# A change to a kernel

A Trainium2 kernel in raw Bass. Each change is traced through the code before it is run; then its result is given, and at the end why.

## The inputs

From the reference program:

~~~python
D_MODEL = 1024
BATCH = 1
SEQ = 256
DEPTH = 2
D_MIX = D_MODEL
D_CONV = D_MIX // 4
D_POOL = D_MIX // 4
D_ATTN = D_MIX // 2
N_HEADS = 4
HEAD_DIM = D_ATTN // (2 * N_HEADS)
V_DIM = 2 * HEAD_DIM
CONV_WIDTH = 31
POOL_WINDOWS = (2, 4, 8, 16)
N_POOL_GROUPS = len(POOL_WINDOWS)
POOL_GROUP_DIM = D_POOL // N_POOL_GROUPS
D_FF = 256 * ((8 * D_MODEL // 3 + 255) // 256)
D_IN = 2 * D_CONV + D_POOL + 3 * D_ATTN
Q_BLOCK = 128
NORM_EPS = 1e-6
GRID_W = 64
CTX_LEN = 256
N_EVEN = (DEPTH + 1) // 2
N_ODD = DEPTH // 2
EPS = 1e-6
FOURIER_GROUPS = 4
FOURIER_GROUP_DIM = 128
FOURIER_WIDTH = FOURIER_GROUPS * FOURIER_GROUP_DIM
CONV_GROUPS = 4
CONV_WIDTH_2 = 512
CONV_K = 3
EVEN_IN = FOURIER_WIDTH + 3 * CONV_WIDTH_2
EVEN_OUT = FOURIER_WIDTH + CONV_WIDTH_2
N_HEADS_2 = 16
N_KV_HEADS = 4
GQA_GROUP = N_HEADS_2 // N_KV_HEADS
HEAD_DIM_2 = 64
Q_DIM = N_HEADS_2 * HEAD_DIM_2
KV_DIM = N_KV_HEADS * HEAD_DIM_2
QKV_OUT = Q_DIM + 2 * KV_DIM
WINDOW = 128
ATT_BLOCK = 128
def setup_inputs(seed=0):
    out = dict(first_inputs(seed))
    for name, value in second_inputs(seed + 1).items():
        if name != "x":
            out[name + "_2"] = value
    return out
def setup_inputs(seed=0):
    import zlib
    import numpy as np
    out = dict(_drawn_inputs(seed))
    spreads = {}
    factors = {'ffn1_norm': 2.698,
     'conv_dw_bias': 2.738,
     'conv_ln_gain': 4.008,
     'conv_ln_bias': 4.471,
     'q_norm': 3.2,
     'k_norm': 3.308,
     'attn_subln': 3.243,
     'ffn2_norm': 3.976,
     'ctx_2': 2.675,
     'b_mod_2': 2.793,
     'norm_mix_g_2': 4.798,
     'norm_ffn_g_2': 12.941,
     'q_norm_g_2': 45.084,
     'k_norm_g_2': 51.369,
     'sink_logit_2': 8.0,
     'b_router_g_2': 34.945,
     'b_router_e_2': 50.732}
    for name, (base, spread) in spreads.items():
        noise = np.random.default_rng([zlib.crc32(name.encode()), seed]).standard_normal(out[name].shape)
        drawn = base * np.exp(spread * noise) if base else spread * noise
        out[name] = __import__('jax').numpy.asarray(drawn.astype(out[name].dtype))
    for name, factor in factors.items():
        out[name] = (out[name] * factor).astype(out[name].dtype)
    return out
~~~

## The kernel

This version passes the check below. Parts that the changes do not touch are left out, as marked.

~~~python
from contextlib import ExitStack
import concourse.bass as bass
import numpy as np
from concourse import mybir
ALU = mybir.AluOpType
ACT = mybir.ActivationFunctionType
X = mybir.AxisListType.X
F32 = mybir.dt.float32
F32R = mybir.dt.float32r
U32 = mybir.dt.uint32
I32 = mybir.dt.int32
P = 128
D = 1024
KD = D // P
SEQ = 256
DEPTH = 2
# ... lines 17 to 20 left out
BANK = 512
# ... lines 22 to 35 left out
EXPERTS = 32
# ... lines 37 to 40 left out
TILES = (4, 2)
BLK = 64
EXTRA = (16, 8)
BLOCKS = tuple(EXPERTS + e for e in EXTRA)
# ... lines 45 to 56 left out
def const_table():
    cols, at = [], {}
    def put(name, a):
        a = np.asarray(a, np.float32).reshape(P, -1)
        at[name] = (sum(c.shape[1] for c in cols), a.shape[1])
        cols.append(a)
    i = np.arange(P)
# ... lines 64 to 70 stand in the diff
    t = np.arange(SEQ)
    freq = (np.float32(10000.0) ** (-np.arange(16, dtype=np.float32) / np.float32(16))).astype(np.float32)
    pos = np.stack([t // 64, t % 64], -1).astype(np.float32)
    ang = (pos[:, :, None] * freq).astype(np.float32).astype(np.float64)
    for name, f in (("cos", np.cos), ("sin", np.sin)):
        put(name, f(ang).reshape(2, P, 32).transpose(1, 0, 2))
# ... lines 77 to 79 left out
    put("dft_l", np.concatenate([np.cos(w) * s, np.sin(w) * s], 1).reshape(2, P, 2 * SEQ).transpose(1, 0, 2))
    dist = np.abs(t[:, None] - t[None, :])
    put("window", np.where(dist <= 128, 0.0, -BIG).reshape(2, P, SEQ).transpose(1, 0, 2))
    put("ndist", (-dist).reshape(2, P, SEQ).transpose(1, 0, 2))
# ... lines 84 to 88 left out
    put("band", band.reshape(4, 2, P, SEQ).transpose(2, 1, 0, 3))
    return np.ascontiguousarray(np.concatenate(cols, 1)), at
def build(nc, A, out):
    G0 = panel_plan()
    _, CA = const_table()
    lam_init = [0.8 - 0.6 * float(np.exp(-0.3 * l)) for l in range(DEPTH)]
# ... lines 95 to 101 stand in the diff
            return ctx.enter_context(nc.sbuf_tensor(name, shape, dt))
        def sem(name):
            return ctx.enter_context(nc.semaphore(name))
        raw = sb("raw", [P, RAW, KD * PC])
        w_hi = sb("w_hi", [P, SPLIT, KD * PC], F32R)
        w_lo = sb("w_lo", [P, SPLIT, KD * PC], F32R)
        t_hi = sb("t_hi", [P, T_COLS], F32R)
        t_lo = sb("t_lo", [P, T_COLS], F32R)
        xres = sb("x_rows", [P, 4, D])
        W = sb("work", [P, R3 + 6144])
        K = sb("consts", [P, CA["resident"][1]])
        ones = sb("ones", [P, P])
        ones_c = sb("ones_over_256", [P, P])
        early = sb("mod_sums_then_router_w", [P, MOD_Q])
        router_w = early[:, 0:DEPTH * KD * NLOG].rearrange("p (l k n) -> p l k n", l=DEPTH, k=KD)
        router_b = sb("router_b", [P, DEPTH, NLOG])
        rows2 = sb("rows2", [P, 2 * HD + HEADS2])
        conv2_w = sb("conv2_w", [P, 4, 3])
        extra_used = sb("extra_blocks", [1, 8], I32)
        eps = sb("eps", [P, 1])
        ss = sb("sum_squares", [P, 64])
        std = sb("std", [P, 64])
# ... lines 124 to 133 stand in the diff
        def k(name):
            a, n = CA[name]
            return K[:, a:a + n]
        def w(a, n):
# ... lines 138 to 140 left out
        def gain(n):
            return w(R3 + 1024 if n < 7 else R1 + 1024 if n == 7 else R1 + 2048, D)
# ... lines 143 to 167 left out
        cols1 = sb("cols1", [P, DEPTH, 2 * CONV_W + 8])
        lam = sb("lam", [P, 8])
        m1 = sb("row_stats", [P, 2, 8])
# ... lines 171 to 200 left out
        ysb = w(R1 + 1024, 1024).rearrange("p (b n) -> p b n", b=2)
        yg = [w(a, 2048).rearrange("p (c n) -> p c n", c=2) for a in (R0, R0 + 2048, R1, R2)]
# ... lines 203 to 231 left out
        r_sl = r(2544, 2, 4)
# ... lines 233 to 238 left out
        r_blk = r(2816, 8, 48)
        r_onehot = r(256, 8, BLK)
# ... lines 241 to 245 left out
        expert_done = sem("expert_panel_done")
# ... lines 247 to 338 left out
        xg_landed = [[sem(f"gathered_{m}_{i}") for i in range(2)] for m in range(DEPTH)]
# ... lines 340 to 345 left out
        y_copied = sem("expert_out_copied")
        y_stored = [sem(f"expert_out_stored_{i}") for i in range(2)]
        ex_landed = [sem(f"extra_raw_landed_{m}") for m in range(DEPTH)]
        ex_gathered = [sem(f"extra_gathered_{m}") for m in range(DEPTH)]
# ... lines 350 to 355 left out
        ex_act = [sem(f"extra_activated_{m}") for m in range(DEPTH)]
        ex_done = [sem(f"extra_block_done_{m}") for m in range(DEPTH)]
        ex_y = [sem(f"extra_out_copied_{m}") for m in range(DEPTH)]
# ... lines 359 to 365 stand in the diff
        TILE0 = [sum(NORMS[:n]) for n in range(13)]
        BANK0 = [2 * t for t in TILE0]
        gain_src = []
        for l in range(DEPTH):
            gain_src += [A["ffn1_norm"][l], A["mix_norm"][l], A["ffn2_norm"][l], A["post_norm"][l]]
        for l in range(DEPTH):
            gain_src += [A["norm_mix_g_2"][l], A["norm_ffn_g_2"][l]]
# ... lines 373 to 378 left out
        MAIN = 6 * EXPERTS
# ... lines 380 to 399 left out
        def _(sp):
            def load(p, j, src, down=False):
                if j in (G0["odd"], G0["odd"] + 1, G0["odd"] + 2, G0["odd"] + 3):
                    sp.wait_ge(expert_done, MAIN - 6 + j - G0["odd"] + 1)
                elif j >= RAW:
                    sp.wait_ge(w_ready, p - RAW + 1)
                dst, landed_in, _ = raw_slot(j)
                sp.dma_start(dst.rearrange("p (k n) -> p k n", k=2 if down else KD), src).then_inc(landed_in, 16)
            def cols(wt, c0):
                return wt.rearrange("(k p) n -> p k n", p=P)[:, :, bass.ds(c0, PC)]
            def rows(wt, k0):
                return wt.rearrange("(k p) n -> p k n", p=P)[:, bass.ds(k0, 2), :]
            sp.dma_start(xres[:, 0:2, :], A["x"][0].rearrange("(t p) d -> p t d", p=P)).then_inc(x_landed, 16)
            def mod_load(f, kk):
                l, c0 = divmod(f * MOD_COLS, 6 * D)
                sp.wait_ge(mod_free, KD * f + kk + 1)
                sp.dma_start(mod_raw, A["w_mod_2"][l][bass.ds(kk * P, P), c0:c0 + MOD_COLS]).then_inc(mod_landed, 16)
            def ffn(f, wg, wu, wd):
# ... lines 418 to 425 left out
                if f % 2:
                    sp.wait_ge(x_ready, 2 * f)
                with sp.Fori(0, 2) as i:
# ... lines 429 to 437 left out
            for l in range(DEPTH):
                ffn(2 * l, A["ffn1_w_gate"][l], A["ffn1_w_up"][l], A["ffn1_w_down"][l])
                panels(f"in{l}", A["w_in"][l], range(0, 9 * PC, PC))
                panels(f"out{l}", A["w_out"][l], range(0, 4 * PC, PC))
                ffn(2 * l + 1, A["ffn2_w_gate"][l], A["ffn2_w_up"][l], A["ffn2_w_down"][l])
            def moe(m):
                w1, w3 = (A[n][m].rearrange("e (p k) n -> p e (k n)", k=KD) for n in ("w1_2", "w3_2"))
                w2 = A["w2_2"][m].rearrange("e (p c) n -> p e (c n)", c=4)
                def part(wt, e, h):
                    return wt[:, bass.ds(e, 1), h * 2048:(h + 1) * 2048]
                def expert_load(y, x, src):
                    sp.wait_ge(expert_done, MAIN * m + y - RAW_UP + 1)
                    sp.dma_start(expert_raw(m, x).rearrange("p (a n) -> p a n", a=1), src).then_inc(expert_landed[x], 16)
                def first_load(x, src):
                    if x < RAW:
                        sp.wait_ge(w_ready, SPLIT_PANELS[m] + x - RAW + 1)
                    else:
                        sp.wait_ge(row_ready, TILE0[10 + 2 * m])
                    sp.dma_start(expert_raw(m, x).rearrange("p (a n) -> p a n", a=1), src).then_inc(expert_landed[x], 16)
# ... lines 457 to 469 left out
                with sp.Fori(2, EXPERTS) as e:
# ... lines 471 to 473 left out
                def extra_loads(e):
                    for j in range(4):
                        sp.dma_start(expert_raw(m, j).rearrange("p (a n) -> p a n", a=1),
                                     part((w1, w3)[j % 2], e, j // 2)).then_inc(ex_landed[m], 16)
                    for h in range(2):
# ... lines 479 to 485 stand in the diff
                    with sp.Fori(1, EXTRA[m]) as i:
                        e = sp.value_load(extra_id[0:1, bass.ds(i, 1)], min_val=0, max_val=EXPERTS - 1)
                        sp.wait_ge(ex_done[m], i)
                        extra_loads(e)
                    sp.wait_ge(ex_done[m], EXTRA[m])
                    sp.drain()
                with sp.Else():
                    sp.drain()
            panels("even", A["w_in_even_2"][0], range(0, 8 * PC, PC))
            panels("even_out", A["w_out_even_2"][0], range(0, 4 * PC, PC))
            moe(0)
            panels("odd", A["w_qkv_2"][0], range(0, 6 * PC, PC))
            panels("odd_out", A["w_o_2"][0], range(0, 4 * PC, PC))
            moe(1)
        @block.tensor
        def _(pe):
            def product(dst, a, b, start, stop):
                pe.matmul(dst, a[0], b[0], start=start, stop=False)
                pe.matmul(dst, a[0], b[1], start=False, stop=False)
                return pe.matmul(dst, a[1], b[0], start=False, stop=stop)
# ... lines 506 to 523 left out
            def mod_product(f, u, kk, bank):
                pe.wait_ge(act_ready, FF_UNITS * f + u)
                pe.wait_ge(mod_landed, 16 * (KD * f + kk) + 16)
                for a, n in ((0, BANK), (BANK, MOD_Q - BANK)):
                    for q in range(4):
                        mm = pe.matmul(ps[32 * q:32 * q + 32, bank + a // BANK, 0:n], cond[:, kk, :],
                                       mod_raw[:, q * MOD_Q + a:q * MOD_Q + a + n], start=True, stop=True)
                mm.then_inc(mod_free, 1)
            def ffn(f, n):
# ... lines 533 to 535 left out
                def gate_up(u, j, par, mk=None):
                    for half in range(2):
                        if half and mk is not None:
                            mod_product(f, u, mk, 6 - 2 * par)
                        p = p0 + (3 * u - 1 if j else 0) + half
                        pe.wait_ge(w_ready, p + 1)
                        wt = hi3(slot(p0 + j + half))
                        for c in range(2):
                            for kk in range(KD):
                                mm = product(ps[:, 4 + 2 * par + c, half * PC:(half + 1) * PC],
# ... lines 546 to 548 left out
                def ffn_down(u, p, j, par, start=False, stop=False):
# ... lines 550 to 552 left out
                    for c in range(2):
                        for t in range(2):
                            for half in range(2):
                                mm = product(ps[:, 2 * t + half, :], T(AT + (2 * par + c) * 256 + t * P, P),
                                             at(wt, slice(None), c, slice(half * BANK, (half + 1) * BANK)),
# ... lines 558 to 571 left out
            def mix1(l):
# ... lines 573 to 587 left out
                for half in range(2):
                    rows_product(p + 3 + half, hT, 2, lambda t: ps[:, 3 + t, half * 256:half * 256 + 256])
                for half in range(2):
                    rows_product(p + 5 + half, hT, 2, lambda t: ps[:, 5 + t, half * 256:half * 256 + 256])
# ... lines 592 to 608 left out
                for half in range(2):
                    rows_product(p + 7 + half, hT, 2, lambda t: ps[:, (7, 0)[t], half * 256:half * 256 + 256])
# ... lines 611 to 615 left out
                for i, src in enumerate((qn, kn)):
                    pe.wait_ge(qkn_ready, 2 * l + i + 1)
                    for t in range(2):
                        for h in range(4):
                            mm = pe.transpose(ps[:, 3 + 2 * i + t, h * P:(h + 1) * P],
                                              src[:, t * 512 + h * P:t * 512 + (h + 1) * P], ident)
# ... lines 622 to 692 left out
            def even():
# ... lines 694 to 696 left out
                for half in range(2):
                    rows_product(p + half, hT4, 4, lambda t: ps[:, t, half * 256:half * 256 + 256])
                def chans(pp, b0):
                    pe.wait_ge(w_ready, pp + 1)
                    for c in range(2):
                        for kk in range(KD):
                            mm = product(ps[:, b0 + c, :], at(hi3(slot(pp)), slice(None), kk, slice(c * P, (c + 1) * P)),
# ... lines 704 to 740 left out
            def moe(m):
                nt, n = TILES[m], 9 + 2 * m
                nb, b0 = BLOCKS[m], EXPERTS * m
# ... lines 744 to 757 left out
                    for u in range(min(t + 1, nt)):
                        mm = pe.matmul(ps[:, 1, t * 32:(t + 1) * 32], tri if u == t else ones[:, :], r_mem[:, u, :],
                                       start=u == 0, stop=u == min(t, nt - 1))
# ... lines 761 to 767 stand in the diff
                    rows = xg[0:BLK, par, :].rearrange("s (p k) -> s k p", k=KD)
                    for kk in range(KD):
                        mm = pe.transpose(ps[:, par, kk * BLK:(kk + 1) * BLK], rows[:, kk, :], ident[0:BLK, 0:BLK])
                    return mm
                def up_half(par, h, w1, w3):
                    for j in range(4):
                        kk = 4 * h + j
                        first = pe.matmul(ps[0:BLK, 2 + par, :], xT[:, par, kk * BLK:(kk + 1) * BLK],
                                          w1[:, j * BANK:(j + 1) * BANK], start=kk == 0, stop=kk == KD - 1)
                        mm = pe.matmul(ps[BLK:P, 2 + par, :], xT[:, par, kk * BLK:(kk + 1) * BLK],
                                       w3[:, j * BANK:(j + 1) * BANK], start=kk == 0, stop=kk == KD - 1)
                    return first, mm
# ... lines 780 to 784 left out
                def down_half(par, h, w2):
                    for j in range(2):
                        c = 2 * h + j
                        for half in range(2):
                            mm = pe.matmul(ps[BLK * half:BLK * half + BLK, 6 + par, :], am[:, par, c * BLK:(c + 1) * BLK],
                                           w2[:, j * D + half * BANK:j * D + (half + 1) * BANK], start=c == 0, stop=c == 3)
                    return mm
                def turn_rows(b, par):
                    if isinstance(b, int):
                        pe.wait_ge(xg_landed[m][par], 8 * (b - par) + 16)
# ... lines 795 to 797 left out
                def up_of(b, par, y):
                    pe.wait_ge(xT_ready, b0 + b + 1)
                    for h in range(2):
                        if h and not isinstance(b, int):
                            pe.wait_ge(xg_landed[m][1 - par], 8 * (b + par) + 16)
# ... lines 803 to 806 left out
                        first, mm = up_half(par, h, expert_raw(m, x1), expert_raw(m, x3))
                        first.then_inc(expert_done, 1)
                        mm.then_inc(expert_done, 1)
                def down_of(b, par, y, fresh=False):
                    pe.wait_ge(mact_ready, b0 + b + 1)
                    if not fresh:
                        pe.wait_ge(y_copied, b0 + b - 1)
                    for h in range(2):
                        x = down_slot(y, h)
                        pe.wait_ge(expert_landed[x], count(EXPERTS - 1 if y == EXPERTS - 1 else b + 1))
                        down_half(par, h, expert_raw(m, x)).then_inc(expert_done, 1)
                def turn_up(b, par):
                    pe.wait_ge(gu_ready, b0 + b + 1)
                    turn_gu(par).then_inc(gt_ready, 1)
                def block_of(b, par, last=False, fresh=False):
                    up_of(b, par, None)
                    if not last:
                        turn_rows(b + 1, 1 - par)
                    down_of(b - 1, 1 - par, None, fresh)
                    turn_up(b, par)
# ... lines 827 to 830 left out
                block_of(1, 1, fresh=m == 0)
                block_of(2, 0, fresh=m == 0)
                block_of(3, 1)
                with pe.Fori(2, EXPERTS // 2 - 1) as i:
                    for v in range(2):
                        block_of(2 * i + v, v)
# ... lines 837 to 843 stand in the diff
                        pe.wait_ge(ex_gathered[m], 16 * i + 16)
                        rows = xg[0:BLK, 0, :].rearrange("s (p k) -> s k p", k=KD)
                        for kk in range(KD):
                            mm = pe.matmul(ps[:, 0, kk * BLK:(kk + 1) * BLK], rows[:, kk, :], ident[0:BLK, 0:BLK],
# ... lines 848 to 860 left out
                        pe.wait_ge(ex_y[m], i + 1)
# ... lines 862 to 926 left out
        def _(act):
            def load(dst, src, s):
                act.dma_start(dst, src).then_inc(s, 16)
            def consts(name):
                a, n = CA[name]
                return A["consts"][:, a:a + n]
            def split(p, j=None, i12=0):
                j = p if j is None else j
                src, landed_in, count = raw_slot(j)
# ... lines 936 to 938 left out
                act.copy(slot(j)[0], src).then_inc(w_hi_ready, 1)
# ... lines 940 to 942 left out
            load(cond[:, :, 0:2], A["cond_cols"], cond_landed)
            load(w(R3 + 2048, 512), consts("ndist"), const_landed)
            load(xres[:, 2:4, :].rearrange("p a b -> p (a b)"), consts("band"), const_landed)
            load(w(R3 + 2560, 1024), A["rows1"].partition_broadcast(P), const_landed)
            act.wait_ge(ones_ready, 1)
            for half in range(2):
                load(pool_bd[64 * half:64 * half + 64, :, :, 64 * half:64 * half + 64].rearrange("p l c n -> p (l c) n"),
                     A["pool_w"].rearrange("l (c h) i o -> h i (l c) o", h=2)[half], const_landed)
            load(cols1[:, :, :], A["cols1"], const_landed)
            load(router_b[:, :, :].rearrange("p l n -> p (l n)"), A["router_b"].partition_broadcast(P), const_landed)
            load(rows2[:, :], A["rows2"].partition_broadcast(P), const_landed)
            load(conv2_w[:, :, :], A["conv2_cols"], const_landed)
# ... lines 955 to 958 left out
            def norm(n, mid=None):
# ... lines 960 to 965 left out
                for t in range(nt // 2, nt):
                    act.activation(hrow[:, t, :], xres[:, t, :], ACT.Square, scale=D ** -0.5, accum_out=ss[:, t:t + 1])
# ... lines 968 to 974 left out
                for j in range(2 * NORMS[n]):
                    act.wait_ge(tr_ready, BANK0[n] + j + 1)
                    act.copy(t_hi[:, j * BANK:(j + 1) * BANK], ps[:, j, :]).then_inc(hT_hi, 1)
                if n < 7:
                    load(gain(n + 1), gain_src[n + 1].partition_broadcast(P), gain_landed)
            def ffn(f):
# ... lines 981 to 990 left out
                with act.Fori(0, 2) as i:
# ... lines 992 to 997 left out
            def mix1(l):
# ... lines 999 to 1011 left out
                act.activation(sqt, psf[:, 3 * BANK:5 * BANK], ACT.Square).then_inc(sq_ready, 1)
# ... lines 1013 to 1017 left out
                act.activation(sqt, psf[:, 5 * BANK:7 * BANK], ACT.Square).then_inc(sq_ready, 1)
# ... lines 1019 to 1087 left out
            def load_taps(l):
                for c in range(2):
                    load(tapw[c].rearrange("p q j m -> p (q j m)"), A["tap_blocks"][l, c], taps_landed)
            load_taps(0)
            def spread_rows(l, v, dst, streams, landed_in):
                for s in streams:
                    a = (6 * l + v) * D
                    load(dst[:, s, :], mod_dram[s, a:a + D].partition_broadcast(P), landed_in)
            def norm_rows(n):
                l, v = divmod(n - 8, 2)
                streams = (0, 1)[:NORMS[n] // 2]
                load(gain(n), gain_src[n].partition_broadcast(P), modb_landed)
                spread_rows(l, 3 * v + 1, sc_rows, streams, modb_landed)
# ... lines 1101 to 1108 stand in the diff
                norm(4 * l + 2, mid=G0[f"ffn{2 * l + 1}"] + 1)
                if l == 1:
                    act.wait_ge(mod_stored, 64 * 2)
                    load(xres[:, 2:4, :], A["ctx_2"][0].rearrange("(t p) d -> p t d", p=P), x_landed)
# ... lines 1113 to 1150 left out
            def moe(m):
                nt, n = TILES[m], 9 + 2 * m
                b0 = EXPERTS * m
                streams = (0, 1)[:nt // 2]
                act.wait_ge(router_landed, 16)
                for h, half in enumerate((t_hi, t_lo)):
                    a = act.copy(half[:, T_ROUTER:T_ROUTER + 8 * NLOG].rearrange("p (k s n) -> p k s n", k=4, s=2)[:, :, 0, :],
# ... lines 1158 to 1168 left out
                def rows_T(b, par):
                    act.wait_ge(xgt_ready, b0 + b + 1)
                    act.copy(xT[:, par, :], ps[:, par, :]).then_inc(xT_ready, 1)
                def up_copy(b, par):
                    act.wait_ge(expert_done, MAIN * m + (6 * b + 2 if not isinstance(b, int) or b else 4))
                    act.copy(gusb[:, par, :], ps[:, 2 + par, :]).then_inc(gu_ready, 1)
                def gate_half(par):
                    return ps[:, 4 + par, :].rearrange("p (c s n) -> p c s n", c=4, s=2)[:, :, 0, :]
                def tanh(b, par):
# ... lines 1178 to 1208 stand in the diff
                        act.copy(xT[:, 0, :], ps[:, 0, :]).then_inc(ex_xT[m], 1)
                        act.wait_ge(ex_up[m], i + 1)
                        act.copy(gusb[:, 0, :], ps[:, 2, :]).then_inc(ex_gu[m], 1)
# ... lines 1212 to 1231 stand in the diff
                p = G0["odd"]
                act.wait_ge(x_ready, 10)
                spread_rows(1, 2, g_rows, (0,), gate_landed)
# ... lines 1235 to 1241 left out
                act.activation(sq2, psf[:, 0:4 * BANK], ACT.Square).then_inc(sq_ready, 1)
# ... lines 1243 to 1279 left out
                for b in range(4):
                    act.copy(t_hi[:, b * BANK:(b + 1) * BANK], ps[:, 4 + b, :]).then_inc(ao_hi, 1)
# ... lines 1282 to 1291 left out
        def _(dve):
            def spread(v, shape):
                return v.unsqueeze(len(shape) - 1).to_broadcast(shape)
            def rest(dst, src, hi):
                return dve.tensor_tensor(dst, src, hi.bitcast(F32), ALU.subtract)
# ... lines 1297 to 1309 left out
            def silu_times(dst, tanh, g, u):
                dve.scalar_tensor_tensor(tanh, tanh, 1.0, g, ALU.add, ALU.mult)
                dve.drain()
                return dve.scalar_tensor_tensor(dst, tanh, 0.5, u, ALU.mult, ALU.mult)
# ... lines 1314 to 1330 left out
            def norm(n, nt, modulated=False, rows_out=True):
                for t in range(nt // 2):
                    dve.tensor_tensor_reduce(hrow[:, t, :], xres[:, t, :], xres[:, t, :], 1 / D, 0.0,
# ... lines 1334 to 1342 left out
                for t in range(nt):
                    dst = hrow[:, t, :] if rows_out else xres[:, t, :]
                    if modulated:
                        dve.scalar_tensor_tensor(dst, xres[:, t, :], rs[:, t:t + 1], sc_rows[:, t // 2, :], ALU.mult, ALU.mult)
                        dve.drain()
                        dve.tensor_tensor(dst, dst, sh_rows[:, t // 2, :], ALU.add).then_inc(row_ready, 1)
                    else:
                        h = dve.scalar_tensor_tensor(dst, xres[:, t, :], rs[:, t:t + 1], gain(n), ALU.mult, ALU.mult)
                        if rows_out:
                            h.then_inc(row_ready, 1)
                if not rows_out:
                    dve.drain().then_inc(x_ready, 1)
            def hT_rest(n, mid=None):
                if mid is not None:
                    split(mid)
                for j in range(2 * NORMS[n]):
                    dve.wait_ge(hT_hi, BANK0[n] + j + 1)
                    a = slice(j * BANK, (j + 1) * BANK)
                    rest(t_lo[:, a], ps[:, j, :], t_hi[:, a]).then_inc(hT_lo, 1)
            def residual(last_panel, scale):
                dve.wait_ge(panel_done, last_panel)
                for t in range(2):
                    dve.scalar_tensor_tensor(xres[:, t, :], psf[:, 2 * t * BANK:(2 * t + 2) * BANK], scale,
                                             xres[:, t, :], ALU.mult, ALU.add)
                dve.drain().then_inc(x_ready, 1)
            def ffn(f):
                p0 = G0[f"ffn{f}"]
                def mod_add(kk, bank):
                    dve.wait_ge(mod_free, KD * f + kk + 2)
                    dve.tensor_tensor(early[:, :], early[:, :], psf[:, bank * BANK:bank * BANK + MOD_Q],
# ... lines 1373 to 1391 left out
                with dve.Fori(0, 2) as i:
# ... lines 1393 to 1398 left out
            def head_norm(src, dst, nh, gain_row, scale, count, mid):
# ... lines 1400 to 1404 left out
                d3 = dst.rearrange("p (h n) -> p h n", n=HD)
                dve.tensor_tensor(d3, src.rearrange("p (h n) -> p h n", n=HD), spread(rs[:, 0:nh], [P, nh, HD]), ALU.mult)
# ... lines 1407 to 1409 left out
            def mix1(l):
# ... lines 1411 to 1425 left out
                head_norm(psf[:, 3 * BANK:5 * BANK], qn, 16, r1[:, 0:HD], HD ** -0.5, 2 * l + 1, p + 8)
                split(p + 9)
                dve.drain()
                head_norm(psf[:, 5 * BANK:7 * BANK], kn, 16, r1[:, HD:2 * HD], 1.0, 2 * l + 2, p + 10)
# ... lines 1430 to 1511 left out
            for l in range(DEPTH):
# ... lines 1513 to 1521 left out
                norm(4 * l + 3, 2, rows_out=False)
            def gated_residual(last_panel, nt, gate_rows):
                dve.wait_ge(gate_landed, gate_rows)
                dve.wait_ge(panel_done, last_panel)
                for t in range(nt):
                    dve.tensor_tensor(prod, psf[:, 2 * t * BANK:(2 * t + 2) * BANK], g_rows[:, t // 2, :], ALU.mult)
# ... lines 1528 to 1573 left out
            def first_max(v, nt, width, mx, eq, cand, oh):
# ... lines 1575 to 1577 left out
                dve.tensor_tensor(eq, v, spread(mx, [P, nt, width]), ALU.is_equal)
# ... lines 1579 to 1583 left out
                dve.tensor_tensor(oh, cand, spread(r_s[:, 15, 0:nt], [P, nt, width]), ALU.is_equal)
                dve.drain()
            def moe(m):
                nt, n, nb, b0, nx = TILES[m], 9 + 2 * m, BLOCKS[m], EXPERTS * m, EXTRA[m]
                dve.wait_ge(router_hi, m + 1)
                for h, half in enumerate((t_hi, t_lo)):
                    v = half[:, T_ROUTER:T_ROUTER + 8 * NLOG].rearrange("p (k s n) -> p k s n", k=4, s=2)
# ... lines 1591 to 1637 left out
                dve.scalar_tensor_tensor(more, iota[:, 1:2 * nt].unsqueeze(1).to_broadcast([P, EXPERTS, 2 * nt - 1]), float(BLK),
# ... lines 1639 to 1644 left out
                src, dst = r_t1, r_xs
                for sh in (1, 2, 4, 8, 16):
                    dve.tensor_copy(dst[:, 0:sh], src[:, 0:sh])
                    dve.tensor_tensor(dst[:, sh:], src[:, sh:], src[:, 0:EXPERTS - sh], ALU.add)
                    dve.drain()
                    src, dst = dst, src
                incl = src
                excl = dst
                dve.tensor_tensor(excl, incl, r_nx, ALU.subtract)
# ... lines 1654 to 1656 left out
                dve.tensor_scalar(r_shift, r_shift, float(EXPERTS - 1), float(BLK), ALU.add, ALU.mult)
# ... lines 1658 to 1660 left out
                dve.scalar_tensor_tensor(sl, pos, float(BLK), bc(r_shift), ALU.is_ge, ALU.mult)
# ... lines 1662 to 1664 left out
                dve.scalar_tensor_tensor(sl, bc(iota[:, 0:32]), float(BLK), sl, ALU.mult, ALU.add)
                dve.drain()
                for kk, oh in enumerate((oh1, oh2)):
                    dve.tensor_tensor(cand, oh, sl, ALU.mult)
                    dve.drain()
                    dve.tensor_reduce(r_sl[:, kk, 0:nt], cand, X, ALU.add)
# ... lines 1671 to 1677 stand in the diff
                    dve.tensor_scalar(r_ini[:, kk, 0:nt], r_sli[:, kk, 0:nt], BLK - 1, None, ALU.bitwise_and)
                dve.drain()
                for kk in range(2):
                    dve.tensor_copy(r_blkf[:, kk, 0:nt], r_blki[:, kk, 0:nt])
                    dve.tensor_copy(r_inf[:, kk, 0:nt], r_ini[:, kk, 0:nt])
                dve.drain()
                for kk in range(2):
                    for t in range(nt):
# ... lines 1686 to 1692 stand in the diff
                bx = lambda v: v.unsqueeze(1).to_broadcast([P, nx, EXPERTS])
                dve.tensor_tensor(ex, ix, bx(excl), ALU.is_ge)
                dve.tensor_tensor(ex2, ix, bx(incl), ALU.is_lt)
                dve.drain()
                dve.tensor_tensor(ex, ex, ex2, ALU.mult)
                dve.drain()
                dve.tensor_tensor(ex, ex, bx(iota[:, 0:32]), ALU.mult)
                dve.drain()
# ... lines 1701 to 1709 stand in the diff
                    return v[:, :, 0, :], v[:, :, 1, :]
                def activate(par):
                    g, u = gate_up(par)
                    q = lambda v: v[:, par, :].rearrange("p (c n) -> p c n", c=4)
                    return silu_times(q(am), q(sgm), g, u)
                def act_rows(b, par):
                    dve.wait_ge(mtanh_ready, b0 + b + 1)
                    activate(par).then_inc(mact_ready, 1)
# ... lines 1718 to 1724 stand in the diff
                    act_rows(b, par)
                act_rows(0, 0)
                block_of(1, 1, fresh=m == 0)
                block_of(2, 0, fresh=m == 0)
                block_of(3, 1)
                with dve.Fori(2, EXPERTS // 2) as i:
# ... lines 1731 to 1745 stand in the diff
                if m == 0:
                    split(G0["odd"])
                    split(G0["odd"] + 1)
                dve.wait_ge(gate_landed, GATE[2 * m + 1])
                for t in range(nt):
                    y1, y2 = yg[t][:, 0, :], yg[t][:, 1, :]
# ... lines 1752 to 1779 left out
            def odd():
# ... lines 1781 to 1844 left out
                for b in range(4):
                    dve.wait_ge(ao_hi, 4 + b + 1)
                    a = slice(b * BANK, (b + 1) * BANK)
# ... lines 1848 to 1854 left out
        @block.gpsimd
        def _(pool):
            def moe(m):
# ... lines 1858 to 1893 stand in the diff
                    for q in range(4):
                        pool.dma_start(zrep[32 * sh:32 * sh + 32, :, q, :],
                                       zpad[32 * q:32 * q + 32, :, sh:sh + ZW]).then_inc(zrep_landed, 16)
            def mod_bias(f):
                l, c0 = divmod(f * MOD_COLS, 6 * D)
                for q in range(4):
                    pool.dma_start(early[32 * q:32 * q + 2, :],
                                   A["b_mod_2"][l, c0 + q * MOD_Q:c0 + (q + 1) * MOD_Q].partition_broadcast(2)
# ... lines 1902 to 1919 left out
            pool.dma_start(router_w, A["router_w"]).then_inc(router_landed, 16)
            moe(0)
            moe(1)
INPUTS = ["x", "ffn1_norm", "ffn1_w_gate", "ffn1_w_up", "ffn1_w_down", "mix_norm", "w_in", "pool_w", "w_out",
          "ffn2_norm", "ffn2_w_gate", "ffn2_w_up", "ffn2_w_down", "post_norm", "ctx_2", "w_mod_2", "b_mod_2",
          "norm_mix_g_2", "norm_ffn_g_2", "w_in_even_2", "w_out_even_2", "w_qkv_2", "w_o_2", "w1_2", "w3_2", "w2_2"]
def kernel(**inputs):
# ... lines 1927 to 1929 left out
    I = {n: np.asarray(v) for n, v in inputs.items()}
# ... lines 1931 to 1934 left out
    a["cols1"] = np.ascontiguousarray(np.concatenate(
        [taps, cols(I["conv_dw_bias"]), cols(I["conv_ln_gain"]), cols(I["conv_ln_bias"]), cols(I["pool_scale"])],
        axis=2).transpose(1, 0, 2))
    step = np.pad(I["conv_dw"], ((0, 0), (0, 4 * TAP_STEPS - CONV_W), (0, 0))).reshape(L, TAP_STEPS, 4, 2, 4, 32)
    blocks = np.zeros((L, 2, 4, 32, 4, TAP_STEPS, 32), np.float32)
    i = np.arange(32)
    blocks[:, :, :, i, :, :, i] = step.transpose(5, 0, 3, 2, 4, 1)
    a["tap_blocks"] = np.ascontiguousarray(blocks.reshape(L, 2, P, 4 * TAP_STEPS * 32))
    a["rows1"] = np.ascontiguousarray(np.concatenate(
        [I["q_norm"], I["k_norm"], I["lambda_q1"], I["lambda_k1"], I["lambda_q2"], I["lambda_k2"],
         I["attn_subln"]], axis=1).reshape(-1))
# ... lines 1946 to 1949 left out
    a["router_w"] = np.ascontiguousarray(
        np.concatenate([I["w_router_g_2"], I["w_router_e_2"]], axis=2).reshape(L, KD, P, NLOG).transpose(2, 0, 1, 3))
    a["router_b"] = np.ascontiguousarray(
        np.concatenate([I["b_router_g_2"], I["b_router_e_2"]], axis=1).reshape(-1))
# ... lines 1954 to 1957 left out
    aps = {n: nc.dram_tensor(f"in_{n}", v.shape, mybir.dt.from_np(v.dtype), kind="ExternalInput").ap()
           for n, v in a.items()}
    out = nc.dram_tensor("out", (1, SEQ, D), F32, kind="ExternalOutput").ap()
# ... lines 1961 to 1963 left out
~~~

## The check

Each version is built for the chip and then run in the instruction-level simulator with its race detector on. The run must end, and the outputs must be finite and agree with the reference within bounds. A version can fail by a data race, a semaphore race, a deadlock, NaN or inf, wrong values, a read of memory that it has not written, or a refusal by the build. The simulator fills memory that was never written with NaN and refuses most reads of bytes that still belong to an earlier tile.

## Change 1, to the kernel above

~~~diff
--- before.py
+++ after.py
@@ -64,7 +64,8 @@
     put("ident", np.eye(P))
     put("tri", i[:, None] < i[None, :])
     put("iota", np.broadcast_to(i, (P, P)))
-    put("tokid", i[:, None] + P * np.arange(4)[None, :])
+    put("tokid", 2 * (i[:, None] + P * (np.arange(8) % 4)[None, :]) + (np.arange(8) // 4)[None, :] - 4096)
+    put("halfid", 8192 + (i >= BLK))
     w = 2 * np.pi * (np.outer(i, i) % P) / P
     put("dft_c", np.cos(w))
     put("dft_ns", -np.sin(w))
@@ -95,7 +96,7 @@
     slopes = [float(np.exp2(np.float32(-8.0 * (h + 1) / HEADS))) for h in range(HEADS)]
     mod_dram = nc.dram_tensor("mod_rows", (2, 2 * 6 * D), F32, kind="Internal").ap()
     h_dram = nc.dram_tensor("router_rows", (4 * P, D), F32, kind="Internal").ap()
-    y_dram = nc.dram_tensor("expert_rows", (BLOCKS[0] * BLK, D), F32, kind="Internal").ap()
+    y_dram = nc.dram_tensor("expert_rows", (4 * P * 4, BANK), F32, kind="Internal").ap()
     R0, R1, R2, R3 = 0, 4096, 4096 + 3072, 4096 + 3072 + 3456
     with ExitStack() as ctx:
         def sb(name, shape, dt=F32):
@@ -124,10 +125,11 @@
         rs = sb("rstd", [P, 64])
         var = sb("variance", [P, 64])
         rt = sb("rstd_error", [P, 64])
-        slot_id = sb("slot_of_token", [P, 4, 2], U32)
         gates = sb("gates", [P, 2, 4])
         table = sb("token_of_slot", [P, BLOCKS[0]], U32)
         table_col = sb("token_of_slot_col", [P, 2], U32)
+        rows_table = sb("row_of_slot", [P, BLOCKS[0]], U32)
+        rows_col = sb("row_of_slot_col", [P, 2], U32)
         extra_id = sb("extra_expert", [P, EXTRA[0]], I32)
         ps = ctx.enter_context(nc.psum_tensor("ps", [P, 8, BANK], F32))
         psf = ps[:, :, :].rearrange("p b c -> p (b c)")
@@ -359,7 +361,6 @@
         ex_stored = [sem(f"extra_out_stored_{m}") for m in range(DEPTH)]
         yg_landed = [sem(f"expert_rows_landed_{i}") for i in range(4)]
         y1_ready = sem("first_expert_weighted")
-        extra_filled = sem("extra_rows_filled")
         combined = sem("tile_combined")
         out_stored = sem("out_stored")
         NORMS = [2, 2, 2, 0, 2, 2, 2, 0, 4, 4, 4, 2]
@@ -479,7 +480,7 @@
                         sp.dma_start(expert_raw(m, 4 + h).rearrange("p (a n) -> p a n", a=1),
                                      part(w2, e, h)).then_inc(ex_landed[m], 16)
                 sp.wait_ge(table_ready, m + 1)
-                used = sp.value_load(extra_used[0:1, 0:1], min_val=0, max_val=EXTRA[m])
+                used = sp.value_load(extra_used[0:1, m:m + 1], min_val=0, max_val=EXTRA[m])
                 with sp.If(used > 0):
                     sp.wait_ge(expert_done, MAIN * (m + 1))
                     extra_loads(sp.value_load(extra_id[0:1, 0:1], min_val=0, max_val=EXPERTS - 1))
@@ -761,7 +762,9 @@
                 mm.then_inc(pos_ready, 1)
                 pe.wait_ge(onehot_ready, m + 1)
                 for i in range(2 * nt):
-                    mm = pe.matmul(ps[0:BLK, 2, 0:nb], r_onehot[:, i, :], r_blk[:, i, 0:nb], start=i == 0, stop=i == 2 * nt - 1)
+                    for half in range(2):
+                        mm = pe.matmul(ps[BLK * half:BLK * half + BLK, 2, 0:nb], r_onehot[:, i, :], r_blk[:, i, 0:nb],
+                                       start=i == 0, stop=i == 2 * nt - 1)
                 mm.then_inc(tps_ready, 1)
                 pe.wait_ge(table_ready, m + 1)
                 def turn(par):
@@ -837,7 +840,7 @@
                 block_of(EXPERTS - 2, 0)
                 block_of(EXPERTS - 1, 1, last=True)
                 down_of(EXPERTS - 1, 1, EXPERTS - 1)
-                used = pe.value_load(extra_used[0:1, 0:1], min_val=0, max_val=EXTRA[m])
+                used = pe.value_load(extra_used[0:1, m:m + 1], min_val=0, max_val=EXTRA[m])
                 with pe.If(used > 0):
                     pe.wait_ge(y_copied, b0 + EXPERTS)
                     with pe.Fori(0, EXTRA[m]) as i:
@@ -1101,8 +1104,6 @@
                 spread_rows(l, 3 * v, sh_rows, streams, modb_landed)
             for l in range(DEPTH):
                 norm(4 * l)
-                if l == 1:
-                    act.dma_start(y_dram[EXPERTS * BLK:, :], A["w_out"][0][0:EXTRA[0] * BLK, :]).then_inc(extra_filled, 16)
                 ffn(2 * l)
                 norm(4 * l + 1, mid=G0[f"in{l}"] + 2)
                 mix1(l)
@@ -1178,31 +1179,20 @@
                     act.wait_ge(gt_ready, b0 + b + 1)
                     act.activation(sgm[:, par, :].rearrange("p (c n) -> p c n", c=4), gate_half(par), ACT.Tanh,
                                    scale=0.5).then_inc(mtanh_ready, 1)
-                def out_rows(row0, par):
-                    return [(y_dram[bass.ds(row0, BLK), half * BANK:(half + 1) * BANK], ysb[BLK * half:BLK * half + BLK, par, :])
-                            for half in range(2)]
-                def store(b, par):
-                    act.wait_ge(y_copied, b0 + b + 1)
-                    for dst, src in out_rows(b * BLK, par):
-                        act.dma_start(dst, src).then_inc(y_stored[par], 16)
-                def block_of(b, par, last=False, stored=True):
+                def block_of(b, par, last=False):
                     up_copy(b, par)
                     if not last:
                         rows_T(b + 1, 1 - par)
                     tanh(b, par)
-                    if stored:
-                        store(b - 1, 1 - par)
                 rows_T(0, 0)
-                block_of(0, 0, stored=False)
+                block_of(0, 0)
                 block_of(1, 1)
                 with act.Fori(1, EXPERTS // 2 - 1) as i:
                     for v in range(2):
                         block_of(2 * i + v, v)
                 block_of(EXPERTS - 2, 0)
                 block_of(EXPERTS - 1, 1, last=True)
-                store(EXPERTS - 1, 1)
-                act.wait_ge(extra_filled, 16)
-                used = act.value_load(extra_used[0:1, 0:1], min_val=0, max_val=EXTRA[m])
+                used = act.value_load(extra_used[0:1, m:m + 1], min_val=0, max_val=EXTRA[m])
                 with act.If(used > 0):
                     with act.Fori(0, EXTRA[m]) as i:
                         act.wait_ge(ex_xgt[m], i + 1)
@@ -1212,20 +1202,24 @@
                         act.wait_ge(ex_gt[m], i + 1)
                         act.activation(sgm[:, 0, :].rearrange("p (c n) -> p c n", c=4), gate_half(0), ACT.Tanh,
                                        scale=0.5).then_inc(ex_tanh[m], 1)
-                        act.wait_ge(ex_y[m], i + 1)
-                        for dst, src in out_rows((i + EXPERTS) * BLK, 0):
-                            act.dma_start(dst, src).then_inc(ex_stored[m], 16)
+                    act.wait_ge(ex_stored[m], 16 * EXTRA[m])
                     act.drain()
                 with act.Else():
                     act.drain()
+                act.wait_ge(expert_done, MAIN * (m + 1))
                 if m == 0:
-                    act.wait_ge(expert_done, MAIN)
                     act.wait_ge(mod_stored, 64 * 4)
                     norm_rows(10)
+                for par in range(2):
+                    act.wait_ge(y_stored[par], 8 * (b0 + EXPERTS))
+                for t in range(nt):
+                    act.dma_start(yg[t].rearrange("p c n -> p (c n)"),
+                                  y_dram.rearrange("(r c) n -> r (c n)", c=4)[t * P:(t + 1) * P, :]).then_inc(yg_landed[t], 16)
+                if m == 0:
                     split(G0["odd"])
                     split(G0["odd"] + 1)
                 for t in range(nt):
-                    act.wait_ge(yg_landed[t], 32 * (m + 1))
+                    act.wait_ge(yg_landed[t], 16 * (m + 1))
                     y1 = yg[t][:, 0, :]
                     act.activation(y1, y1, ACT.Copy, scale=gates[:, 0, t:t + 1]).then_inc(y1_ready, 1)
             def odd():
@@ -1671,7 +1665,6 @@
                     dve.drain()
                 for kk in range(2):
                     dve.tensor_copy(r_sli[:, kk, 0:nt], r_sl[:, kk, 0:nt])
-                    dve.tensor_copy(slot_id[:, 0:nt, kk], r_sl[:, kk, 0:nt])
                 dve.drain()
                 for kk in range(2):
                     dve.tensor_scalar(r_blki[:, kk, 0:nt], r_sli[:, kk, 0:nt], 6, None, ALU.logical_shift_right)
@@ -1686,7 +1679,7 @@
                         i = kk * nt + t
                         dve.tensor_scalar(r_onehot[:, i, :], iota[:, 0:BLK], r_inf[:, kk, t:t + 1], None, ALU.is_equal)
                         dve.tensor_scalar(r_blk[:, i, 0:nb], iota[:, 0:nb], r_blkf[:, kk, t:t + 1],
-                                          k("tokid")[:, t:t + 1], ALU.is_equal, ALU.mult)
+                                          k("tokid")[:, 4 * kk + t:4 * kk + t + 1], ALU.is_equal, ALU.mult)
                 dve.drain().then_inc(onehot_ready, 1)
                 ix = spread(iota[:, 0:nx], [P, nx, EXPERTS])
                 ex, ex2 = r_ex[:, 0:nx, :], r_ex2[:, 0:nx, :]
@@ -1701,9 +1694,11 @@
                 dve.tensor_reduce(r_exid[:, 0:nx], ex, X, ALU.add)
                 dve.drain()
                 dve.tensor_copy(extra_id[:, 0:nx], r_exid[:, 0:nx])
-                dve.tensor_copy(extra_used[0:1, 0:1], incl[0:1, EXPERTS - 1:EXPERTS])
+                dve.tensor_copy(extra_used[0:1, m:m + 1], incl[0:1, EXPERTS - 1:EXPERTS])
                 dve.wait_ge(tps_ready, m + 1)
-                dve.tensor_copy(table[0:BLK, 0:nb], ps[0:BLK, 2, 0:nb])
+                dve.tensor_scalar(rows_table[:, 0:nb], ps[:, 2, 0:nb], 2.0, k("halfid"), ALU.mult, ALU.add)
+                dve.drain()
+                dve.tensor_scalar(table[0:BLK, 0:nb], rows_table[0:BLK, 0:nb], 2, None, ALU.logical_shift_right)
                 dve.drain().then_inc(table_ready, 1)
                 def gate_up(par):
                     v = ps[:, 4 + par, :].rearrange("p (c s n) -> p c s n", c=4, s=2)
@@ -1718,7 +1713,7 @@
                 def out_rows(b, par, done, fresh=False):
                     dve.wait_ge(expert_done, MAIN * m + done)
                     if not fresh:
-                        dve.wait_ge(y_stored[par], 16 * (b0 + b - par))
+                        dve.wait_ge(y_stored[par], 8 * (b0 + b - par))
                     dve.tensor_copy(ysb[:, par, :], ps[:, 6 + par, :]).then_inc(y_copied, 1)
                 def block_of(b, par, fresh=False):
                     out_rows(b - 1, 1 - par, 6 * b + 4, fresh)
@@ -1731,15 +1726,15 @@
                     for v in range(2):
                         block_of(2 * i + v, v)
                 out_rows(EXPERTS - 1, 1, MAIN)
-                used = dve.value_load(extra_used[0:1, 0:1], min_val=0, max_val=EXTRA[m])
+                used = dve.value_load(extra_used[0:1, m:m + 1], min_val=0, max_val=EXTRA[m])
                 with dve.If(used > 0):
-                    dve.wait_ge(y_stored[0], 16 * (b0 + EXPERTS))
+                    dve.wait_ge(y_stored[0], 8 * (b0 + EXPERTS))
                     with dve.Fori(0, EXTRA[m]) as i:
                         dve.wait_ge(ex_tanh[m], i + 1)
                         activate(0).then_inc(ex_act[m], 1)
                         dve.wait_ge(ex_done[m], i + 1)
                         dve.tensor_copy(ysb[:, 0, :], ps[:, 6, :]).then_inc(ex_y[m], 1)
-                        dve.wait_ge(ex_stored[m], 32 * i + 32)
+                        dve.wait_ge(ex_stored[m], 16 * i + 16)
                     dve.drain()
                 with dve.Else():
                     dve.drain()
@@ -1858,36 +1853,53 @@
                 nt, b0 = TILES[m], EXPERTS * m
                 pool.wait_ge(table_ready, m + 1)
                 pool.wait_ge(h_stored, 64 if m == 0 else 96)
-                def rows_of(b, par):
+                def rows_in(b, par):
                     pool.tensor_copy(table_col[0:BLK, par:par + 1], table[0:BLK, bass.ds(b, 1)])
                     pool.drain()
                     return pool.indirect_dma_start(out=xg[0:BLK, par, :], out_offset=None, in_=h_dram,
-                                                   in_offset=bass.IndirectOffsetOnAxis(ap=table_col[0:BLK, par:par + 1], axis=0))
+                                                   in_offset=bass.IndirectOffsetOnAxis(ap=table_col[0:BLK, par:par + 1], axis=0),
+                                                   bounds_check=nt * P - 1, oob_is_err=False)
+                def rows_out(b, par):
+                    pool.tensor_copy(rows_col[:, par:par + 1], rows_table[:, bass.ds(b, 1)])
+                    pool.drain()
+                    return pool.indirect_dma_start(out=y_dram, in_=ysb[:, par, :], in_offset=None,
+                                                   out_offset=bass.IndirectOffsetOnAxis(ap=rows_col[:, par:par + 1], axis=0),
+                                                   bounds_check=4 * nt * P - 1, oob_is_err=False)
                 def gather(b, par, first=False):
                     if not first:
                         pool.wait_ge(xgt_ready, b0 + b - 1)
-                    rows_of(b, par).then_inc(xg_landed[m][par], 16)
+                    rows_in(b, par).then_inc(xg_landed[m][par], 16)
+                def scatter(b, par, first=False):
+                    pool.wait_ge(y_copied, b0 + b + 1)
+                    if not first:
+                        pool.wait_ge(y_stored[1 - par], 8 * (b0 + b + par))
+                    rows_out(b, par).then_inc(y_stored[par], 16)
                 gather(0, 0, True)
                 gather(1, 1, True)
-                with pool.Fori(1, EXPERTS // 2) as i:
+                gather(2, 0)
+                scatter(0, 0, first=m == 0)
+                gather(3, 1)
+                scatter(1, 1)
+                with pool.Fori(2, EXPERTS // 2) as i:
                     gather(2 * i, 0)
+                    scatter(2 * i - 2, 0)
                     gather(2 * i + 1, 1)
-                used = pool.value_load(extra_used[0:1, 0:1], min_val=0, max_val=EXTRA[m])
+                    scatter(2 * i - 1, 1)
+                scatter(EXPERTS - 2, 0)
+                scatter(EXPERTS - 1, 1)
+                used = pool.value_load(extra_used[0:1, m:m + 1], min_val=0, max_val=EXTRA[m])
                 with pool.If(used > 0):
                     pool.wait_ge(xgt_ready, b0 + EXPERTS)
+                    for par in range(2):
+                        pool.wait_ge(y_stored[par], 8 * (b0 + EXPERTS))
                     with pool.Fori(0, EXTRA[m]) as i:
-                        rows_of(i + EXPERTS, 0).then_inc(ex_gathered[m], 16)
-                        pool.wait_ge(ex_stored[m], 32 * i + 32)
+                        rows_in(i + EXPERTS, 0).then_inc(ex_gathered[m], 16)
+                        pool.wait_ge(ex_y[m], i + 1)
+                        rows_out(i + EXPERTS, 0).then_inc(ex_stored[m], 16)
+                        pool.wait_ge(ex_stored[m], 16 * i + 16)
                     pool.drain()
                 with pool.Else():
                     pool.drain()
-                for par in range(2):
-                    pool.wait_ge(y_stored[par], 16 * (b0 + EXPERTS))
-                for t in range(nt):
-                    for kk in range(2):
-                        pool.indirect_dma_start(out=yg[t][:, kk, :], out_offset=None, in_=y_dram,
-                                                in_offset=bass.IndirectOffsetOnAxis(ap=slot_id[:, t, kk:kk + 1], axis=0)
-                                                ).then_inc(yg_landed[t], 16)
             def spread_glu(l):
                 pool.wait_ge(z_ready, l + 1)
                 for sh in range(4):
~~~

### Trace

1. Hunks in order.
 - Constants: `tokid` grows from 4 to 8 columns and is re-encoded; `halfid` [P,1] is new.
 - DRAM: `y_dram` becomes (2048, 512).
 - SBUF: `slot_id` (32 B) goes; `rows_table` (48 U32, 192 B) and `rows_col` (8 B) come. With 5 more constant columns that is about 190 B net per partition.
 - Semaphores: `extra_filled` goes, with its fill DMA and wait.
 - SP, PE, ACT, DVE and Pool read `extra_used[0:1, m:m+1]`.
 - PE: the table matmul also fills partitions 64..127 of bank 2.
 - ACT: per-block stores go; it loads `yg` by plain DMA, and `yg_landed` counts 16 per m.
 - DVE: builds `rows_table` and `table`; `y_stored` thresholds halve.
 - Pool: bounded gathers, new scatters of `ysb`, and no final gathers.

2. Encoding. For token tok and choice kk, `tokid` is 2·tok+kk−4096. `r_blk` is the block match times that, and i = kk·nt+t picks column `4 * kk + t`, which is right for nt=4 and nt=2. A filled slot gets ps = 2·tok+kk−4096, so `2.0 … k("halfid")` gives 4·tok+2·kk+half. Token 300, kk 1, half 1: 2(601−4096)+8192+1 = 1203 = 4·300+3. An empty slot gives 8192 or 8193.
 Does `table` become 2·tok+kk? The scalar of `logical_shift_right` is 2, a shift by two bits, just as 6 divides by 64. 1202>>2 = 300, and empty gives 2048. Correct.

3. Operands of that code. `ps[:, 2, 0:nb]` is VectorE's single PSUM input, `halfid` is a [P,1] float32 scalar, and the output is SBUF. A `dve.drain()` sits between writing and reading `rows_table`. All values stay far below 2^24. `rows_table` is written for all 128 partitions and nb columns before `table_ready`, and Pool waits on that.

4. PE table matmul. Two open groups share bank 2: do their start flags clear each other? Outputs are partitions 0..63 and 64..127, different quadrants; the Trainium skill's PSUM page says the clear covers only the quadrants written and that groups in different quadrants are independent. `tps_ready` sits on the last matmul, and matmuls complete in program order. DVE reads after it, and PE goes on only after `table_ready`.

5. Row layout. y_dram row 4·tok+2·kk+half holds 512 columns, and `ysb` partitions 0..63 are half 0, 64..127 half 1. `(r c) n -> r (c n)` with c=4 gives kk0 half0, kk0 half1, kk1 half0, kk1 half1: 2048 numbers matching `yg[t]` as [2,1024]. Each token has one slot per choice, so rows 0..2047 (m=0) or 0..1023 (m=1) are all written, and filled slots never repeat a row. Empty indices exceed 2047 and 1023, with `oob_is_err=False`.

6. `y_stored` counts: one scatter of 16 per block.
 - m=0, DVE `out_rows(2,0)` waits 8·2=16, scatter 0. `out_rows(3,1)` waits 8·(3−1)=16, scatter 1.
 - Middle, block 17: 8·16=128, eight odd scatters (1..15).
 - Block 31: 8·30=240, fifteen.
 - m=1 block 0: 8·32=256, all sixteen even scatters of m=0.
 Can a later scatter fill an earlier count? Scatter b+2 needs `y_copied` from the copy that follows the wait, so no.

7. Pool scatters. `scatter(1,1)` waits `y_stored[0]` ≥ 8·(1+1)=16; `scatter(2,0)` waits `y_stored[1]` ≥ 16; block 31 waits 256; m=1 block 0 waits `y_stored[1]` ≥ 256. Each is the full count of the preceding scatter, so scatters are serial and `rows_col[:,par]` is free when rewritten. `table_col` for gather b is free because `xgt_ready` ≥ b0+b−1 follows PE's `xg_landed` wait for b−2.

8. Deadlock? Pool order: gather 0, 1, 2, scatter 0, gather 3, scatter 1, gather 4, scatter 2, gather 5.
 - Scatter 0 needs `down_of(0)`, inside PE `block_of(1)` after `turn_rows(2)`, which needs gather 2, already issued.
 - Gather 3 is needed only in `block_of(2)`.
 - In the loop at b=4, `up_of` waits `xg_landed[1]` ≥ 8·4+16=48, gather 5. Pool first does scatter 2, whose `down_of(2)` is in `block_of(3)`. Good.
 - At b=5 it waits gather 6 (`xg_landed[0]` ≥ 64); scatter 3 needs `down_of(3)` in `block_of(4)`. Good.
 - Last trip i=15: gather 30, scatter 28, gather 31, scatter 29, then scatters 30 and 31. No cycle.

9. The ACT store block removed waits on `y_copied`. Did anything lean on them? `tanh(b)` overwrites `sgm[par]` after `gt_ready`; PE `turn_up(b)` follows `down_of(b-1)`, which waits for `mact_ready` b, so activation b−2 has ended. `rows_T` is guarded by transposes that follow the previous `up_of`. `gusb` is guarded by PE order and `expert_done`. The printed `mact_ready` and `gu_ready` waits carry the reuse.

10. Extras. Pool waits both `y_stored` totals, then gathers, waits `ex_y` i+1, scatters, and waits `ex_stored` 16i+16. DVE waits the same count before the next copy. ACT waits 16·EXTRA after its loop. One increment of 16 per trip matches all of them. `extra_used` has 8 columns and DVE writes column m before `table_ready`; SP, PE and Pool wait on `table_ready`, and ACT reaches it through PE's chain.

11. `yg` loads. `yg[2]` spans R1..R1+2048 and covers `ysb` at R1+1024. ACT waits `expert_done` MAIN·(m+1), both `y_stored` totals 8·(b0+32), and `ex_stored` in the branch, so copies and stores are over. Each tile now takes one DMA, matching 16·(m+1). The m=1 scatter over `y_dram` follows the m=0 loads through `y1_ready` and the DVE work after it; DVE's own consuming lines 1752 on are left out.

12. Empty slots in gathers. They used to fetch row 0; now rows past `nt * P - 1` leave `xg` as it was. Does PE transpose unwritten bytes? The definition of `xg` is left out; `ysb` and `yg` are views of `work`, reused by earlier phases, so older finite data there is plausible but unproved. If finite, a transpose keeps each slot in its own column, the products keep slots separate, and the scatter drops empty rows. The Trainium skill does not say what the builder does here.

13. Weighing. Encoding, layout, counts, order and reuse close on printed lines. The riskiest new access is the transpose of rows that a bounded gather skipped, which cannot mix into used rows as long as it is finite; index 8192 closes the scatter side. What remains is a read of unwritten `xg`, possible only if that buffer was never used before. The forecast is that the version passes.

Verdict before the run: it passes the check (chance of passing: 75 in 100).

### Result

The version passed the check.

## Why change 1 passed

A near version failed with a data race:

~~~text
RaceCondition: Single-core race (core 0)
WRITE(extra_blocks) without proper synchronization with prior op READ(extra_blocks) which is Pool_sequencer instruction #463, but this WRITE is only synchronized with Pool_sequencer instructions through #462.
Prior Instruction I-16522 :  PL TensorLoad out=[R[Pool_tmp_load_extra_blocks_16521]] in=[dt.int32@extra_blocks_set:[[8, 1], [1, 1]]] 
Current Instruction I-16200 : DVE TensorCopy out=[dt.int32@extra_blocks_set:[[8, 1], [1, 1]]] in=[dt.float32@work_set+8575:[[16768, 1], [1, 1]]] 
~~~

From that version to this one (the hunks that bear on the fault; one other is left out):

~~~diff
--- before.py
+++ after.py
@@ -481,5 +481,5 @@
                                      part(w2, e, h)).then_inc(ex_landed[m], 16)
                 sp.wait_ge(table_ready, m + 1)
-                used = sp.value_load(extra_used[0:1, 0:1], min_val=0, max_val=EXTRA[m])
+                used = sp.value_load(extra_used[0:1, m:m + 1], min_val=0, max_val=EXTRA[m])
                 with sp.If(used > 0):
                     sp.wait_ge(expert_done, MAIN * (m + 1))
@@ -841,5 +841,5 @@
                 block_of(EXPERTS - 1, 1, last=True)
                 down_of(EXPERTS - 1, 1, EXPERTS - 1)
-                used = pe.value_load(extra_used[0:1, 0:1], min_val=0, max_val=EXTRA[m])
+                used = pe.value_load(extra_used[0:1, m:m + 1], min_val=0, max_val=EXTRA[m])
                 with pe.If(used > 0):
                     pe.wait_ge(y_copied, b0 + EXPERTS)
@@ -1193,5 +1193,5 @@
                 block_of(EXPERTS - 2, 0)
                 block_of(EXPERTS - 1, 1, last=True)
-                used = act.value_load(extra_used[0:1, 0:1], min_val=0, max_val=EXTRA[m])
+                used = act.value_load(extra_used[0:1, m:m + 1], min_val=0, max_val=EXTRA[m])
                 with act.If(used > 0):
                     with act.Fori(0, EXTRA[m]) as i:
@@ -1695,5 +1695,5 @@
                 dve.drain()
                 dve.tensor_copy(extra_id[:, 0:nx], r_exid[:, 0:nx])
-                dve.tensor_copy(extra_used[0:1, 0:1], incl[0:1, EXPERTS - 1:EXPERTS])
+                dve.tensor_copy(extra_used[0:1, m:m + 1], incl[0:1, EXPERTS - 1:EXPERTS])
                 dve.wait_ge(tps_ready, m + 1)
                 dve.tensor_scalar(rows_table[:, 0:nb], ps[:, 2, 0:nb], 2.0, k("halfid"), ALU.mult, ALU.add)
@@ -1727,5 +1727,5 @@
                         block_of(2 * i + v, v)
                 out_rows(EXPERTS - 1, 1, MAIN)
-                used = dve.value_load(extra_used[0:1, 0:1], min_val=0, max_val=EXTRA[m])
+                used = dve.value_load(extra_used[0:1, m:m + 1], min_val=0, max_val=EXTRA[m])
                 with dve.If(used > 0):
                     dve.wait_ge(y_stored[0], 8 * (b0 + EXPERTS))
@@ -1888,5 +1888,5 @@
                 scatter(EXPERTS - 2, 0)
                 scatter(EXPERTS - 1, 1)
-                used = pool.value_load(extra_used[0:1, 0:1], min_val=0, max_val=EXTRA[m])
+                used = pool.value_load(extra_used[0:1, m:m + 1], min_val=0, max_val=EXTRA[m])
                 with pool.If(used > 0):
                     pool.wait_ge(xgt_ready, b0 + EXPERTS)
~~~

The place that could most easily have broken is `extra_used`. It is written by DVE once per `m` and read by SP, PE, ACT, DVE and Pool near the end of each `moe(m)`.

Before change 1, Pool issued its final `yg` gathers after its `value_load`. ACT waited for those on `yg_landed`, so that chain likely ordered Pool's read before DVE's next write; the DVE lines consuming `y1_ready` are left out. Change 1 moves the `yg` loads to ACT, which waits for Pool's scatters on `y_stored`, and on `ex_stored` when the `If` is taken. `y_stored` covers the main scatters, and the `value_load` comes after the last of them. When the `If` is not taken, no printed increment follows the load on Pool before `moe(1)` waits on `table_ready`, which DVE raises after its write.

The near version kept one cell, `extra_used[0:1, 0:1]`. Its message names the pair: Pool's TensorLoad, #463, against DVE's TensorCopy, synchronized only through #462. That is the `m` = 0 read against the `m` = 1 write, because Pool's `m` = 1 load comes after its wait on `table_ready`, which follows that write.

The line `dve.tensor_copy(extra_used[0:1, m:m + 1], …)`, with matching columns in the five loads, gives each `m` its own bytes. The deciding rule comes from the message: a write must be ordered after an earlier read of the same bytes.

The trace in hindsight. The forecast was right, but the place that broke in the near version was closed on half its hazard. Step 10 says "DVE writes column m before `table_ready`", which covers only the read after the write. It never asks whether Pool's `m` = 0 load precedes DVE's `m` = 1 write, the reason for two columns.

Recounted: 1203, the waits of 16, 128, 240 and 256, and the `xg_landed` waits of 48 and 64 all hold.

Step 12 rests on the left-out definition of `xg`; the pass settles that doubt for this run, not for the chip. Step 11's link from `y1_ready` to DVE also rests on left-out lines; the pass supports it.

To carry over. When a change moves an engine's last awaited DMAs to another engine, check each read left after its final signal against the next phase's write of the same bytes. Separate columns per phase remove that need here.
